# A change to a kernel

A Trainium2 kernel in Tile. Each change is traced through the code before it is run; then its result is given, and at the end why.

## The inputs

From the reference program:

~~~python
D_MODEL = 1024
BATCH = 1
SEQ = 512
DEPTH = 1
N_META = 16
BLOCK_Q = 128
EPS = 1e-6
NEG_INF = -1e30
SSM_WIDTH = D_MODEL // 2
SSM_GROUP = 16
SSM_GROUPS = SSM_WIDTH // SSM_GROUP
SSM_STATE = 64
DT_MIN = 1e-3
DT_MAX = 1e-1
ATT_HEADS = 4
QK_DIM = 64
V_DIM = 2 * QK_DIM
ATT_WIDTH = ATT_HEADS * V_DIM
QK_COLS = ATT_HEADS * 2 * QK_DIM
IN_COLS = SSM_WIDTH + 2 * QK_COLS + ATT_WIDTH + 2 * D_MODEL
SPLITS = (SSM_WIDTH,
          SSM_WIDTH + QK_COLS,
          SSM_WIDTH + 2 * QK_COLS,
          SSM_WIDTH + 2 * QK_COLS + ATT_WIDTH,
          SSM_WIDTH + 2 * QK_COLS + ATT_WIDTH + D_MODEL)
D_FF = ((8 * D_MODEL // 3 + 127) // 128) * 128
CONV_W = 3
DEPTH_2 = 2
CHUNK = 64
D_MIX = D_MODEL
GROUP_W = D_MIX // 4
NORM_EPS = 1e-6
MASK_VALUE = -1e30
GATE_FLOOR = 1e-20
A_KERNEL = 31
B_HEADS = 4
B_DK = GROUP_W // B_HEADS
B_DV = GROUP_W // B_HEADS
C_HEADS = 4
C_HEADDIM = GROUP_W // C_HEADS
C_GROUPS = 2
C_STATE = 128
C_CONV = 4
D_HEADS = 4
D_Q_RANK = 256
def setup_inputs(seed=0):
    out = dict(first_inputs(seed))
    for name, value in second_inputs(seed + 1).items():
        if name != "x":
            out[name + "_2"] = value
    return out
def setup_inputs(seed=0):
    import zlib
    import numpy as np
    out = dict(_drawn_inputs(seed))
    spreads = {}
    factors = {'ssm_a_re': 8.0,
     'ssm_a_im': 2.803,
     'ssm_log_dt': 2.808,
     'ssm_b_re': 3.942,
     'ssm_b_im': 3.935,
     'ssm_c_re': 3.981,
     'ssm_c_im': 3.941,
     'ssm_glu_b': 8.0,
     'q_norm_g': 4.218,
     'k_norm_g': 4.335,
     'subln_g': 3.981,
     'conv_b': 6.959,
     'post_norm_g_2': 3.042,
     'a_dw_b_2': 4.817,
     'a_ln_g_2': 8.0,
     'a_ln_b_2': 8.0,
     'a_pw_b_2': 5.95,
     'b_norm_g_2': 6.365,
     'c_norm_g_2': 3.848,
     'd_qa_g_2': 8.0,
     'd_kva_g_2': 8.0}
    for name, (base, spread) in spreads.items():
        noise = np.random.default_rng([zlib.crc32(name.encode()), seed]).standard_normal(out[name].shape)
        drawn = base * np.exp(spread * noise) if base else spread * noise
        out[name] = jnp.asarray(drawn.astype(out[name].dtype))
    for name, factor in factors.items():
        out[name] = (out[name] * factor).astype(out[name].dtype)
    return out
~~~

## The kernel

This version passes the check below. Parts that the changes do not touch are left out, as marked.

~~~python
from contextlib import ExitStack
import numpy as np
import concourse.bass as bass
import concourse.tile as tile
from concourse import mybir
F32 = mybir.dt.float32
F32R = mybir.dt.float32r
I32 = mybir.dt.int32
AF = mybir.ActivationFunctionType
ALU = mybir.AluOpType
AX = mybir.AxisListType
T = 528
HT = 264
NM = 16
S = 512
GW = 1024
# ... lines 17 to 23 stand in the diff
def rev(x):
    return reversed(list(enumerate(x)))
class Layout:
    def __init__(self):
        self.off = {}
        self.n = 0
    def add(self, name, w):
        self.off[name] = (self.n, w)
        self.n += w
def _cols(v):
    v = np.asarray(v)
    return np.ascontiguousarray(v.reshape(-1, 128).T)
def vec_parts(d):
    parts = []
    def put(name, a):
        a = np.asarray(a, np.float32)
        parts.append((name, a.reshape(128, -1)))
    put("n1g", _cols(d["norm1_g"][0]))
    put("n2g", _cols(d["norm2_g"][0]))
    put("qg", np.tile(d["q_norm_g"][0], 2))
    put("kg", np.tile(d["k_norm_g"][0], 2))
    put("slg", d["subln_g"][0])
    put("glub", _cols(d["ssm_glu_b"][0]))
    put("cw", np.stack([_cols(d["conv_w"][0][k]) for k in range(3)], 1))
# ... lines 48 to 53 left out
    dd = d["ssm_d"][0].reshape(16, 32).T
# ... lines 55 to 87 left out
def big_consts():
    q = np.arange(128)[:, None]
    c = np.arange(T)[None, :]
# ... lines 91 to 93 left out
def const_parts():
# ... lines 95 to 99 left out
    qm = np.arange(128)[:, None]
    km = np.arange(16)[None, :]
    dm = (qm - km).astype(np.float32)
    put("distm", np.where(dm >= 0, dm, np.float32(2.56e32)))
# ... lines 104 to 106 left out
    dm = np.zeros((128, 2, 16))
    for p in range(32):
        dm[p, p // 16, p % 16] = 1.0
    put("dmask", dm)
# ... lines 111 to 129 left out
OFF2 = dict(a_val=0, a_glu=256, a_gate=512, b_q=768, b_f=1024, b_i=1280, b_gate=1536, c_xbc=1792, c_dt=2560,
# ... lines 131 to 136 left out
def blk(W, ks, c0, c1):
    n = c1 - c0
    w = W[ks[0] * 128:(ks[-1] + 1) * 128, c0:c1]
    return w.reshape(len(ks), 128, n).transpose(1, 0, 2).reshape(128, len(ks) * n)
# ... lines 141 to 143 left out
def weight_order():
# ... lines 145 to 157 left out
    for n in range(8):
        o.append(("wo", n))
# ... lines 160 to 164 left out
    for l in range(2):
# ... lines 166 to 168 left out
        f("b_f", 2), f("b_q", 2), f("kvm", 2), f("d_cq", 2), f("b_i", 2)
# ... lines 170 to 176 left out
        for n in range(8):
            o.append(("out2t" if l else "out2", (l, n)))
    return o
def pack_weights(d, order):
    gs = []
    k8 = list(range(8))
    for kind, i in order:
        if kind == "u":
            g = blk(d["w_in"][0], [2 * i, 2 * i + 1], 0, 512)
        elif kind == "in":
            g = blk(d["w_in"][0], k8, i * 128, i * 128 + 128)
        elif kind == "glu":
            g = blk(d["ssm_glu_w"][0], [0, 1, 2, 3], i * 256, i * 256 + 256)
        elif kind == "so":
            g = np.concatenate([blk(d["w_ssm_out"][0], [0, 1, 2, 3], i * 128, i * 128 + 128),
                                blk(d["w_att_out"][0], [0, 1, 2, 3], i * 128, i * 128 + 128)], 1)
        elif kind == "wo":
            g = blk(d["w_o"][0], k8, i * 128, i * 128 + 128)
        elif kind == "up":
            g = blk(d["w_up"][0], k8, i * 128, i * 128 + 128)
        elif kind == "dn":
            a, b, n = i
            g = blk(d["w_down"][0], list(range(a, b)), n * 128, n * 128 + 128)
        elif kind == "in2":
# ... lines 201 to 213 left out
        elif kind == "sm":
# ... lines 215 to 226 left out
        elif kind == "pw":
            g = blk(d["a_pw_w_2"][i], [0, 1], 0, 256)
        elif kind == "out2":
            l, n = i
            g = blk(d["w_out_2"][l], k8, n * 128, n * 128 + 128)
        elif kind == "out2t":
# ... lines 233 to 240 left out
def pack(d):
# ... lines 242 to 245 left out
    xT = np.ascontiguousarray(h.T.reshape(8, 128, T))
# ... lines 247 to 262 left out
class Build:
# ... lines 264 to 267 left out
    def __init__(self, ctx, tc, ap, dbg=None):
# ... lines 269 to 272 left out
        self.vl, self.cl = layouts()
        ec = ctx.enter_context
        self.cp = ec(tc.tile_pool(name="cp", bufs=1))
        self.up = ec(tc.tile_pool(name="up", bufs=1))
        self.wp = ec(tc.tile_pool(name="wp", bufs=4))
        self.sp = ec(tc.tile_pool(name="sp", bufs=4))
        self.dp = ec(tc.tile_pool(name="dp", bufs=1, space=bass.MemoryType.DRAM))
        self.pp = ec(tc.tile_pool(name="pp", bufs=1, space=bass.MemoryType.PSUM))
        self.free_units = list(range(self.NU))
        self.owner = {}
        self.nid = 0
        self.worder = weight_order()
        self.wq = []
        self.tasks = []
        self.wnext = 0
    def chain(self):
        first = []
        def mm(**kw):
            i = self.nc.tensor.matmul(**kw)
            if first:
                self.tc.keep_in_program_order(i)
            first.append(i)
        return mm
    def uid(self, s):
# ... lines 297 to 305 stand in the diff
        return t
    def free(self, *ts):
        for t in ts:
            i = self.owner.pop(id(t))[0]
            self.free_units.append(i)
    def psum(self, tag, bufs):
        return self.pp.tile([128, 512], F32, tag=tag, name=self.uid(tag), bufs=bufs)
    def pj(self):
        return self.psum("pj", 3)
    def sA(self):
        return self.psum("sA", 2)
    def sB(self):
        return self.psum("sB", 2)
    def so(self):
        return self.psum("so", 1)
    def small(self, w, dt=F32, tag=None, bufs=None):
        kw = {} if bufs is None else {"bufs": bufs}
        return self.sp.tile([128, w], dt, tag=tag or f"s{w}", name=self.uid("s"), **kw)
    def const(self, shape, nm, dt=F32):
        return self.cp.tile(shape, dt, tag=nm, name=nm)
    def v(self, name, a=0, b=None):
        o, w = self.vl.off[name]
        return self.vec[:, o + a:o + (w if b is None else b)]
    def c(self, name, a=0, b=None):
        o, w = self.cl.off[name]
        return self.cst[:, o + a:o + (w if b is None else b)]
# ... lines 332 to 340 left out
    def pump(self):
        for g in list(self.tasks):
            if next(g, self) is self:
                self.tasks.remove(g)
    def drain(self):
        while self.tasks:
            self.pump()
    def _fetch(self, ahead=HP):
        nc = self.nc
        i = self.wnext
        self.wnext += 1
        kind, a = self.worder[i]
        n = GW
        if kind == "dn":
            n = (a[1] - a[0]) * 128
        elif kind == "pw" or kind == "sm" and a[1] == 0:
            n = 512
        with self.tc.high_priority(offset=ahead):
            raw = self.wp.tile([128, GW], F32, tag="wr", name=self.uid("wr"), bufs=3)
            h = self.wp.tile([128, GW], F32R, tag="wh", name=self.uid("wh"))
            l = self.wp.tile([128, GW], F32R, tag="wl", name=self.uid("wl"))
            cs = [slice(0, n)] if i else [slice(0, 512), slice(512, GW)]
            for c in cs:
                nc.sync.dma_start(out=raw[:, c], in_=self.ap["wst"][i, :, c])
            eng = nc.gpsimd if self.lpool(i, kind, a) else nc.vector
            for c in cs:
                nc.scalar.activation(out=h[:, c], in_=raw[:, c], func=AF.Copy)
                eng.tensor_tensor(out=l[:, c], in0=raw[:, c], in1=h.bitcast(F32)[:, c], op=ALU.subtract)
        self.wq.append((self.worder[i], h, l))
# ... lines 370 to 380 stand in the diff
        k, h, l = self.wq.pop(0)
        assert k == key, (k, key)
        return h, l
    def mm3(self, out, wh, wl, w0, M, nk, xs, sl, kstep=128, mid=False):
        mm = self.nc.tensor.matmul
        for k in range(nk):
            if mid and k == nk // 2:
                self.pump()
            a = wh[:, w0 + k * kstep:w0 + k * kstep + M]
            b = wl[:, w0 + k * kstep:w0 + k * kstep + M]
            xh, xl = xs[k]
            mm(out=out, lhsT=a, rhs=xh[:, sl], start=k == 0, stop=False)
            mm(out=out, lhsT=a, rhs=xl[:, sl], start=False, stop=False)
            mm(out=out, lhsT=b, rhs=xh[:, sl], start=False, stop=k == nk - 1)
    def projh(self, w, w0, nk, xs, kstep=128, halves=H1, mid=False):
        for sl in halves:
            if mid and sl.start > NM:
                self.tick()
            p = self.pj()[:, :sl.stop - sl.start]
            self.mm3(p, w[0], w[1], w0, 128, nk, xs, sl, kstep)
            yield sl, p
    def split(self, src, n0=0, n1=T):
        nc = self.nc
        xh = self.unit(F32R, "xh")
        xl = self.unit(F32R, "xl")
        nc.scalar.activation(out=xh[:, n0:n1], in_=src, func=AF.Copy)
        nc.vector.tensor_tensor(out=xl[:, n0:n1], in0=src, in1=xh.bitcast(F32)[:, n0:n1], op=ALU.subtract)
        return xh, xl
    def split_scale(self, src, scale, xh, xl):
        self.nc.scalar.activation(out=xh, in_=src, func=AF.Copy, scale=scale)
# ... lines 411 to 419 left out
    def rsq(self, ss, scale, eps, w, add=None):
        V = self.nc.vector
        P = ss.shape[0]
        m, y, t, h = (self.small(w, tag=f"rq{w}", bufs=8)[:P] for _ in range(4))
        if add is None:
# ... lines 425 to 428 left out
        V.tensor_scalar(out=ti, in0=m.bitcast(I32), scalar1=1, scalar2=None, op0=ALU.arith_shift_right)
        V.tensor_scalar(out=yi, in0=ti, scalar1=-1.0, scalar2=float(0x5f3759df), op0=ALU.mult, op1=ALU.add)
        V.tensor_scalar(out=h, in0=m, scalar1=-0.5, scalar2=None, op0=ALU.mult)
# ... lines 432 to 438 left out
    def ns_add(self, st, n, src, hs, eng):
        nc = self.nc
        if n == 0:
            nc.scalar.activation(out=st["A"][:, hs], in_=src, func=AF.Square)
        else:
            s = self.unit()
            nc.scalar.activation(out=s[:, hs], in_=src, func=AF.Square)
# ... lines 446 to 471 left out
    def split_g(self, xn, n, x, g, hs):
        xh, xl = xn[n]
# ... lines 474 to 503 left out
    def u_stage(self):
        nc = self.nc
        V = nc.vector
        mm = nc.tensor.matmul
        g = self.v("n1g")
        full = slice(0, T)
# ... lines 510 to 516 left out
        ws = [self.weights(("u", j)) for j in range(4)]
        self.tc.keep_in_program_order(nc.sync.dma_start(out=self.u_lam[:, :256], in_=self.ap["s5p"][:, 1024:1280]))
        self.tc.keep_in_program_order(nc.sync.dma_start(out=self.dist, in_=self.ap["big"]))
        for k in range(8):
# ... lines 521 to 526 left out
            for (n, hf), p in zip(tiles, ps):
                sl = slice(hf * HT, hf * HT + HT)
                c = slice((k % 2) * 512 + n * 128, (k % 2) * 512 + n * 128 + 128)
                h, lo = ws[k // 2][0][:, c], ws[k // 2][1][:, c]
# ... lines 531 to 544 left out
        for (n, hf), p in zip(tiles, ps):
# ... lines 546 to 549 left out
        self.xn = xg
        return U
    def range_red(self, y, k, x, shift, sp=None):
        V = self.nc.vector
# ... lines 554 to 558 left out
        if sp is None:
# ... lines 560 to 562 left out
        V.tensor_scalar(out=k, in0=k, scalar1=MAG, scalar2=None, op0=ALU.add)
        V.tensor_scalar(out=k, in0=k, scalar1=-MAG, scalar2=None, op0=ALU.add)
        V.scalar_tensor_tensor(out=y, in0=k, scalar=-C1, in1=x, op0=ALU.mult, op1=ALU.add)
        V.scalar_tensor_tensor(out=y, in0=k, scalar=-C2, in1=y, op0=ALU.mult, op1=ALU.add)
        V.scalar_tensor_tensor(out=y, in0=k, scalar=-C3, in1=y, op0=ALU.mult, op1=ALU.add)
        if sp is None:
# ... lines 569 to 571 left out
        V.tensor_scalar(out=y, in0=y, scalar1=3.1415925, scalar2=-3.1415925, op0=ALU.min, op1=ALU.max)
# ... lines 573 to 585 left out
        V = nc.vector
# ... lines 587 to 605 left out
        V.tensor_mul(out=ar, in0=are, in1=dt)
        V.tensor_mul(out=th, in0=aim, in1=dt)
# ... lines 608 to 620 left out
        V.tensor_mul(out=L[:, 1], in0=cs, in1=mag.unsqueeze(1).to_broadcast([128, 2, 16]))
# ... lines 622 to 624 left out
        V.tensor_mul(out=ta, in0=L[:, 2], in1=L[:, 1])
        V.tensor_sub(out=L[:, 3, 0], in0=ta[:, 0], in1=ta[:, 1])
        V.tensor_mul(out=tb[:, 0], in0=L[:, 2, 0], in1=L[:, 1, 1])
        V.tensor_mul(out=tb[:, 1], in0=L[:, 2, 1], in1=L[:, 1, 0])
        V.tensor_add(out=L[:, 3, 1], in0=tb[:, 0], in1=tb[:, 1])
# ... lines 630 to 632 left out
        V.tensor_mul(out=r4, in0=mag, in1=mag)
        V.tensor_mul(out=r4, in0=r4, in1=r4)
# ... lines 635 to 644 left out
        V.tensor_mul(out=t1, in0=are, in1=are)
        V.tensor_mul(out=t2, in0=aim, in1=aim)
        V.tensor_add(out=den, in0=t1, in1=t2)
        V.reciprocal(out=den, in_=den)
        V.tensor_scalar(out=nre, in0=LR[:, 1], scalar1=-1.0, scalar2=None, op0=ALU.add)
        V.tensor_mul(out=t1, in0=nre, in1=are)
        V.tensor_mul(out=t2, in0=LI[:, 1], in1=aim)
        V.tensor_add(out=t1, in0=t1, in1=t2)
        V.tensor_mul(out=fr, in0=t1, in1=den)
        V.tensor_mul(out=t1, in0=LI[:, 1], in1=are)
        V.tensor_mul(out=t2, in0=nre, in1=aim)
        V.tensor_sub(out=t1, in0=t1, in1=t2)
        V.tensor_mul(out=fi, in0=t1, in1=den)
# ... lines 658 to 670 left out
        V.tensor_mul(out=w1, in0=br, in1=frb)
        V.tensor_mul(out=w2, in0=bi, in1=fib)
        V.tensor_sub(out=bbr, in0=w1, in1=w2)
        V.tensor_mul(out=w1, in0=bi, in1=frb)
        V.tensor_mul(out=w2, in0=br, in1=fib)
        V.tensor_add(out=bbi, in0=w1, in1=w2)
# ... lines 677 to 682 left out
        V.tensor_tensor(out=dmv, in0=self.c("dmask").unsqueeze(1).to_broadcast([128, 16, 32]),
                        in1=self.v("sd").unsqueeze(2).to_broadcast([128, 16, 32]), op=ALU.mult)
# ... lines 685 to 693 left out
    def s5_prep(self, q):
        nc = self.nc
        V, G = nc.vector, nc.gpsimd
# ... lines 697 to 704 left out
        nc.scalar.activation(out=ct[:, :, :32], in_=ca, func=AF.Copy)
        nc.scalar.activation(out=stt[:, :, :32], in_=sa, func=AF.Copy)
# ... lines 707 to 719 left out
        def outer(dst, j0, br, bi, neg):
# ... lines 721 to 724 left out
            for t, (x1, x2, op) in zip(dst, (((lr, b_r), (li, b_i), 0), ((lr, b_i), (li, b_r), 1))):
# ... lines 726 to 744 left out
        for src in (Pr, Pi):
# ... lines 746 to 749 left out
            nc.scalar.activation(out=t[:, :512], in_=p, func=AF.Copy)
# ... lines 751 to 759 left out
        V.tensor_tensor(out=Ks, in0=p[:, :128], in1=self.dmv[:, pr].rearrange("p a c -> p (a c)"), op=ALU.add)
# ... lines 761 to 782 left out
    def s5_main(self, q, U, st):
        nc = self.nc
        V, G = nc.vector, nc.gpsimd
# ... lines 786 to 814 left out
        V.tensor_tensor(out=w(m[0], 0), in0=w(Zr, 0), in1=w(CT, 0), op=ALU.mult)
        G.tensor_tensor(out=w(m[1], 0), in0=w(Zi, 0), in1=w(ST, 0), op=ALU.mult)
        V.tensor_tensor(out=w(Zr, 0), in0=w(Zr, 0), in1=w(ST, 0), op=ALU.mult)
        G.tensor_tensor(out=w(Zi, 0), in0=w(Zi, 0), in1=w(CT, 0), op=ALU.mult)
        Sr, Si = CT, ST
        V.tensor_tensor(out=w(Sr, 1), in0=w(m[0], 0), in1=w(m[1], 0), op=ALU.subtract)
        V.tensor_tensor(out=w(Si, 1), in0=w(Zr, 0), in1=w(Zi, 0), op=ALU.add)
# ... lines 822 to 828 left out
        for a in range(2):
            p = self.sA()
            for kk in range(2):
# ... lines 832 to 834 left out
                ws = slice(k * 128, k * 128 + 128)
                nc.tensor.matmul(out=o, lhsT=st["Tz"][:, ws], rhs=U[:, cs], start=True, stop=False)
                nc.tensor.matmul(out=o, lhsT=st["Or"][:, ws], rhs=Sr[:, cs], start=False, stop=False)
                nc.tensor.matmul(out=o, lhsT=st["Oi"][:, ws], rhs=Si[:, cs], start=False, stop=True)
            nc.scalar.activation(out=ys[:, a * HT:a * HT + HT], in_=p[:, :HT], func=AF.Copy)
# ... lines 840 to 855 left out
    def s5_proj(self, w, w0, xs, kstep):
        for hf in range(2):
            p = self.pj()[:, :2 * (T // 4 - 2)]
# ... lines 859 to 861 left out
        xs = []
        for k in range(4):
            y = self.ycs[k]
            with self.tc.issue_after(self.last):
                self.nc.scalar.activation(out=y, in_=y, func=AF.Gelu_apprx_tanh)
            xs.append(self.split(y))
        self.hb = self.const([128, 4], "s_hb")
        self.nc.vector.tensor_scalar(out=self.hb, in0=self.v("glub"), scalar1=0.5, scalar2=None, op0=ALU.mult)
        return xs
    def glu(self, n, w, xs):
        t = self.unit()
        for hf, p in self.s5_proj(w, (n % 2) * 128, xs, 256):
            self.nc.scalar.activation(out=self.ph(t)[:, 2 * hf:2 * hf + 2], in_=p.rearrange("p (j c) -> p j c", j=2), func=AF.Tanh,
                                      bias=self.hb[:, n:n + 1], scale=0.5)
        self.nc.vector.scalar_tensor_tensor(out=self.ph(t), in0=self.ph(t), scalar=1.0, in1=self.ph(self.ycs[n]), op0=ALU.add, op1=ALU.mult)
        xh, xl = self.unit(F32R, "xh"), self.unit(F32R, "xl")
        tv, hv, lv = (self.ph(x) for x in (t, xh, xl))
        self.nc.scalar.activation(out=hv, in_=tv, func=AF.Copy, scale=0.5)
        self.nc.vector.scalar_tensor_tensor(out=lv, in0=tv, scalar=0.5, in1=hv.bitcast(F32), op0=ALU.mult, op1=ALU.subtract)
        self.free(t, self.ycs[n])
        return xh, xl
    def evac(self, f, w, hs):
        for sl, p in self.projh(w, 0, 8, self.xn, halves=hs, mid=True):
            self.nc.vector.tensor_tensor(out=f[:, sl], in0=p, in1=self.r[:, sl], op=ALU.mult)
# ... lines 886 to 902 stand in the diff
        yield
        dst[i] = p
    def k_parts(self, f):
        nc = self.nc
        ks = []
        for j in range(2):
            a, b = (slice(o * 64, o * 64 + 64) for o in (j, 1 - j))
            t = self.unit(F32R, "ks")
            nc.scalar.activation(out=t[a], in_=f[a], func=AF.Copy)
            nc.gpsimd.tensor_tensor(out=t[b], in0=f[a], in1=t[a].bitcast(F32), op=ALU.subtract)
            ks.append(t)
        return ks
    def q_parts(self, f):
        nc = self.nc
        qs = []
        lo = self.unit(F32R, "ql")
        for j in range(2):
            a, b = (slice(o * 64, o * 64 + 64) for o in (j, 1 - j))
            t = self.unit(F32R, "qq")
            nc.scalar.activation(out=t[a, :S], in_=f[a, NM:], func=AF.Copy)
            nc.scalar.activation(out=t[b, :S], in_=f[a, NM:], func=AF.Copy)
            nc.gpsimd.tensor_tensor(out=lo[a, :S], in0=f[a, NM:], in1=t[a, :S].bitcast(F32), op=ALU.subtract)
            qs.append(t)
# ... lines 926 to 928 left out
        V = nc.vector
# ... lines 930 to 932 left out
        V.tensor_tensor(out=t, in0=lv[:, :, 0], in1=lv[:, :, 1], op=ALU.mult)
        e = self.const([128, 2], "le")
        V.tensor_reduce(out=e, in_=t, axis=AX.X, op=ALU.add)
        nc.scalar.activation(out=e, in_=e, func=AF.Exp)
        self.nlam = self.const([128, 1], "nlam")
        V.tensor_sub(out=self.nlam, in0=e[:, 1:2], in1=e[:, 0:1])
        V.tensor_scalar(out=self.nlam, in0=self.nlam, scalar1=-0.2, scalar2=None, op0=ALU.add)
# ... lines 940 to 944 left out
        V.tensor_scalar(out=self.qg, in0=self.v("qg"), scalar1=0.125, scalar2=None, op0=ALU.mult)
        self.slg = self.const([128, 1], "slgs")
        V.tensor_scalar(out=self.slg, in0=self.v("slg"), scalar1=1.0 - 0.2, scalar2=None, op0=ALU.mult)
    def v_fill(self, w, i):
        f = self.unit()
        self.evac(f, w, H1)
        self.spawn(self.v_tokens(f, i))
    def v_tokens(self, f, i):
# ... lines 953 to 957 left out
        nc.scalar.activation(out=vt[:, :512], in_=pt, func=AF.Copy)
# ... lines 959 to 963 left out
    def attention_meta(self):
        nc = self.nc
        V = nc.vector
        yield
        pp = [self.sB() for _ in range(2)]
        for h in range(4):
            for j in range(2):
                sl = slice(j * 64, j * 64 + 64)
                nc.tensor.matmul(out=pp[j][:16, h * 16:h * 16 + 16], lhsT=self.qm[sl, h], rhs=self.km[sl, h],
# ... lines 973 to 979 left out
        V.tensor_reduce(out=mx, in_=s3, axis=AX.X, op=ALU.max)
        V.tensor_tensor(out=s3, in0=s3, in1=mx.unsqueeze(2).to_broadcast([16, 8, 16]), op=ALU.subtract)
        nc.scalar.activation(out=s[:16, :128], in_=s[:16, :128], func=AF.Exp)
        V.tensor_reduce(out=mx, in_=s3, axis=AX.X, op=ALU.add)
        V.reciprocal(out=mx, in_=mx)
        m2 = mx.rearrange("p (h j) -> p h j", j=2)
        V.tensor_scalar(out=m2[:, :, 1], in0=m2[:, :, 1], scalar1=self.nlam[:16], scalar2=None, op0=ALU.mult)
        V.tensor_tensor(out=s3, in0=s3, in1=mx.unsqueeze(2).to_broadcast([16, 8, 16]), op=ALU.mult)
        w = s[:16, 128:192].rearrange("p (h k) -> p h k", h=4)
        V.tensor_tensor(out=w, in0=s4[:, :, 0], in1=s4[:, :, 1], op=ALU.add)
# ... lines 990 to 993 left out
        V.tensor_copy(out=s[:16, 192:256], in_=pt[:16, :64])
# ... lines 995 to 1001 left out
        nc.scalar.activation(out=sq[:16, :512], in_=po[:16], func=AF.Square)
        V.tensor_reduce(out=ss, in_=sq[:16, :512].rearrange("p (h d) -> p h d", h=4), axis=AX.X, op=ALU.add)
        r = self.rsq(ss, 1.0 / 128, EPS, 4)
        V.tensor_tensor(out=sq[:16, :512].rearrange("p (h d) -> p h d", h=4), in0=po[:16].rearrange("p (h d) -> p h d", h=4),
                        in1=r.unsqueeze(2).to_broadcast([16, 4, 128]), op=ALU.mult)
# ... lines 1007 to 1011 left out
        V.tensor_copy(out=self.om, in_=pt[:, :64])
# ... lines 1013 to 1015 left out
    def meta_out(self, h):
        xh, xl = self.yatt[h]
        self.split_scale(self.om[:, h * 16:h * 16 + 16], self.slg, xh[:, :NM], xl[:, :NM])
    def attention_head(self, h, qs, ks):
        nc = self.nc
        V = nc.vector
        while qs[h] is None or ks[h] is None or self.vts[h] is None or (h and h - 1 not in self.heads_scored):
            yield
        q, k, vt = qs[h], ks[h], self.vts[h]
# ... lines 1025 to 1031 left out
        def scores(i):
# ... lines 1033 to 1039 left out
            for n, c in enumerate(cs):
# ... lines 1041 to 1046 left out
                for j in range(2):
                    m = mx[:, 8 + j:9 + j] if n else mc[j]
                    V.tensor_tensor_reduce(out=pj[i, j][:, c], in0=p[j][:, :c.stop - c.start],
                                           in1=bias[:, T - W + c.start:T - W + c.stop], scale=-1.0,
# ... lines 1051 to 1062 left out
        def weights(i):
# ... lines 1064 to 1070 left out
            nc.scalar.activation(out=wt[:, :(i + 1) * 128], in_=pt[:, :(i + 1) * 128], func=AF.Copy)
# ... lines 1072 to 1096 left out
        s = self.unit()
        ss = self.small(8, tag="ass", bufs=2)
        nc.scalar.activation(out=s[:, :S], in_=po, func=AF.Square)
        V.tensor_reduce(out=ss[:, :4], in_=s[:, :S].rearrange("p (i d) -> p i d", i=4), axis=AX.X, op=ALU.add)
        V.tensor_tensor(out=ss[:, 4:], in0=sm[:, :4], in1=sm[:, :4], op=ALU.mult)
        V.tensor_scalar(out=ss[:, 4:], in0=ss[:, 4:], scalar1=EPS, scalar2=None, op0=ALU.mult)
        r = self.rsq(ss[:, :4], 1.0 / 128, None, 4, add=ss[:, 4:])
        V.tensor_tensor(out=s[:, :S].rearrange("p (i d) -> p i d", i=4), in0=po.rearrange("p (i d) -> p i d", i=4),
                        in1=r.unsqueeze(2).to_broadcast([128, 4, 128]), op=ALU.mult)
        yield
        yield
        pt = self.sB()
        self.transposes(pt, lambda j: s[:, j * 128:j * 128 + 128])
        self.yatt[h] = xh, xl = self.unit(F32R, "xh"), self.unit(F32R, "xl")
        self.split_scale(pt, self.slg, xh[:, NM:], xl[:, NM:])
        self.free(s)
        self.heads_done.append(h)
        if self.om is not None:
            self.meta_out(h)
    def block1(self):
        nc = self.nc
        V, G = nc.vector, nc.gpsimd
        self.setup()
        U = self.u_stage()
# ... lines 1121 to 1126 stand in the diff
        self.yatt = [None] * 4
        s5 = [self.s5_task(q, U[q]) for q in range(4)]
        next(s5[0])
        self.spawn(s5[0])
        self.step = 0
        def tick():
            self.step += 1
            if self.step in self.S5_STARTS:
                self.spawn(s5[self.S5_STARTS.index(self.step) + 1])
            self.pump()
        self.tick = tick
        for n in range(4):
            self.qk_fill(self.weights(("in", 8 + n)), self.v("kg"), ks, self.km, n)
            tick()
            self.qk_fill(self.weights(("in", 4 + n)), self.qg, qs, self.qm, n)
            tick()
            self.v_fill(self.weights(("in", 12 + n)), n)
            self.spawn(self.attention_head(n, qs, ks))
            tick()
        self.spawn(self.attention_meta())
# ... lines 1147 to 1152 stand in the diff
            tick()
        for n in range(self.GLU_AT):
            gate_fill(n)
        self.free(self.u_bb, self.u_c, *self.u_s5, *self.cta)
        xs = self.glu_in()
        for n in range(self.GLU_AT, self.GLU_AT + 2):
            gate_fill(n)
        yssm = []
        for n in range(4):
            if n % 2 == 0:
                w = self.weights(("glu", n // 2))
            yssm.append(self.glu(n, w, xs))
            if n % 2:
                tick()
        for x in xs:
            self.free(*x)
        for n in range(self.GLU_AT + 2, 16):
            gate_fill(n)
        for x in self.xn:
            self.free(*x)
        self.drain()
        self.free(self.r, self.dist, self.vm)
        self.hT = [self.unit(F32, "hT") for _ in range(8)]
# ... lines 1176 to 1180 left out
        for n in range(8):
            w = self.weights(("so", n))
            g, ta = gss[n], gas[n]
            for i, p in self.s5_proj(w, 0, yssm, 128):
                gv = g.rearrange("p (c h i) -> p h c i", h=2, i=2)[:, i, T0 // 4:]
                V.scalar_tensor_tensor(out=gv, in0=gv, scalar=1.0, in1=p.rearrange("p (i c) -> p c i", i=2)[:, T0 // 4 - 2:],
                                       op0=ALU.add, op1=ALU.mult)
            for sl, p in self.projh(w, 512, 4, yatt, halves=HG):
                V.scalar_tensor_tensor(out=ta[:, sl], in0=ta[:, sl], scalar=1.0, in1=p, op0=ALU.add, op1=ALU.mult)
            G.tensor_tensor(out=g[:, T0:], in0=g[:, T0:], in1=ta[:, T0:], op=ALU.add)
            xh, xl = self.unit(F32R, "xh"), self.unit(F32R, "xl")
            self.split_scale(g[:, T0:], 0.5, xh[:, T0:], xl[:, T0:])
            mixed.append((xh, xl))
            self.dump("mixed2", g[:, T0:], lambda d: d[n * 128:(n + 1) * 128, T0:])
# ... lines 1195 to 1198 left out
        xn = self.xn_new()
        for n in range(8):
            w = self.weights(("wo", n))
            for sl, p in self.projh(w, 0, 8, mixed, halves=HG):
                V.tensor_tensor(out=self.hT[n][:, sl], in0=self.hT[n][:, sl], in1=p, op=ALU.add)
            x = self.hT[n][:, T0:]
            self.split_g(xn, n, x, self.v("n2g"), slice(T0, T))
            self.ns_add(st, n, x, slice(T0, T), G)
        self.ln_exp_table()
        for n in range(8):
            self.dump("h1", self.hT[n][:, T0:], lambda d: d[n * 128:(n + 1) * 128, T0:])
# ... lines 1210 to 1212 left out
        self.ffn(xn, st)
    def ffn_conv(self, t, s):
        nc = self.nc
        V = nc.vector
        cw = self.v("cw").rearrange("p (k t) -> p k t", k=3)
        c = self.unit()
        V.tensor_scalar(out=c[:, :S], in0=s[:, 16:T], scalar1=cw[:, 2, t:t + 1], scalar2=self.v("cb", t, t + 1),
# ... lines 1220 to 1226 left out
    def ffn(self, xn, st):
        nc = self.nc
        V, G = nc.vector, nc.gpsimd
        r = st["R"]
        for a, b in FFN_PARTS:
            acts = []
            for t in range(a, b):
                w = self.weights(("up", t))
                ps = list(self.projh(w, 0, 8, xn, halves=HG))
                if t == 0:
                    self.ns_finish(st, slice(T0, T))
# ... lines 1238 to 1241 left out
                G.tensor_tensor(out=c[:, :S], in0=c[:, :S], in1=r[:, NM:], op=ALU.mult)
                w = self.weights(("up", 22 + t))
                pb = self.pj()
                self.mm3(pb, w[0], w[1], 0, 128, 8, xn, slice(NM, T))
# ... lines 1246 to 1249 left out
            if last:
                for x in xn:
# ... lines 1252 to 1254 left out
                self.xn = self.xn_new()
            for n in range(8):
# ... lines 1257 to 1259 left out
                x = self.hT[n][:, NM:]
                V.tensor_tensor(out=x, in0=x, in1=p, op=ALU.add)
                if last:
                    self.split_g(self.xn, n, x, self.v("preg0"), slice(0, S))
# ... lines 1264 to 1269 left out
        V = nc.vector
# ... lines 1271 to 1279 left out
        V.tensor_copy(out=ang, in_=pos[:, :S])
        V.tensor_scalar(out=ang, in0=ang, scalar1=self.c("invf"), scalar2=None, op0=ALU.mult)
# ... lines 1282 to 1313 left out
    def fm(self, l, nm, i):
        w = self.weights(("in2", (l, nm, i)))
        p = self.pj()
        self.mm3(p, w[0], w[1], 0, 128, 8, self.xn, slice(0, S), mid=True)
        return p
    def tm(self, l, nm, N=256):
        mm = self.nc.tensor.matmul
        ws = [self.weights(("in2", (l, nm, i))) for i in range(2)]
        for b in range(2):
            p = self.pj()
            for u in range(2):
# ... lines 1325 to 1328 left out
                for k in range(8):
                    c = slice((k % 4) * 256, (k % 4) * 256 + N)
                    h, lo = ws[k // 4][0][:, c], ws[k // 4][1][:, c]
                    xh, xl = self.xn[k]
# ... lines 1333 to 1339 left out
    def conf_conv(self, l, ths):
        nc = self.nc
        V, G = nc.vector, nc.gpsimd
        for i in range(2):
            while ths[i] is None:
# ... lines 1345 to 1350 left out
            nc.scalar.activation(out=e[:, n0:S], in_=th[:, :S - n0], func=AF.Copy, scale=aw[:, i, 30 - n0:31 - n0])
            rest = list(range(n0 + 1, 31))
            for o in range(1, n0):
                V.scalar_tensor_tensor(out=c[:, o:S], in0=th[:, :S - o], scalar=aw[:, i, 30 - o:31 - o], in1=c[:, o:S],
                                       op0=ALU.mult, op1=ALU.add)
                if o % self.TAPS == 0:
                    if rest:
                        k = rest.pop(0)
                        t = self.unit()
                        nc.scalar.activation(out=t[:, :S - k], in_=th[:, :S - k], func=AF.Copy, scale=aw[:, i, 30 - k:31 - k])
# ... lines 1361 to 1369 left out
    def conf_rest(self, l):
# ... lines 1371 to 1378 left out
        for b in range(2):
# ... lines 1380 to 1388 left out
            nc.scalar.activation(out=ln[b][:, :S], in_=pt, func=AF.Copy)
# ... lines 1390 to 1544 left out
    def hgrn_score(self, D, X, li, m):
# ... lines 1546 to 1548 left out
        if 1 < m < 64:
            p = self.sB()
            for w in range(4):
                ws = slice(w * 128, w * 128 + 128)
                mm(out=p[:, ws], lhsT=a[:, ws], rhs=c[:, ws], start=True, stop=True)
# ... lines 1554 to 1562 left out
        for w in range(4):
            for hh, sl in rev(hs):
                if m == 1:
                    ws = slice(w * 128, w * 128 + 128)
                    chain(out=p[hh][:, ws], lhsT=a[sl, ws], rhs=c[sl, ws], start=True, stop=True)
# ... lines 1568 to 1570 left out
        for hh in range(2):
# ... lines 1572 to 1574 left out
            else:
                nc.scalar.activation(out=self.v4(D[hh])[0:64, :, 64:128],
                                     in_=p[hh][:64, :256].rearrange("p (w t) -> p w t", w=4), func=AF.Copy)
    def hgrn_task(self, l, i, q_, k_, b_):
# ... lines 1579 to 1613 left out
        nc.scalar.activation(out=kt[:, :384], in_=pt[:, :384], func=AF.Copy)
# ... lines 1615 to 1648 left out
        nc.scalar.activation(out=s[:, :S], in_=po, func=AF.Square)
# ... lines 1650 to 1680 left out
    def ssd_dt(self, l, m):
# ... lines 1682 to 1712 left out
        nc.scalar.activation(out=self.hsel, in_=js[:, 4:8], func=AF.Copy)
# ... lines 1714 to 1718 left out
        nc.scalar.activation(out=bd[:16, :S], in_=m[:16, :S], func=AF.Copy)
# ... lines 1720 to 1744 left out
    def ssd_group(self, l, g):
# ... lines 1746 to 1748 left out
        while self.dtt is None:
# ... lines 1750 to 1774 left out
        nc.scalar.activation(out=bt[:, :384], in_=pt[:, :384], func=AF.Copy, scale=0.25)
# ... lines 1776 to 1824 left out
        nc.scalar.activation(out=s[:, :S], in_=y[:, :S], func=AF.Square)
# ... lines 1826 to 1836 left out
    def tok_norm(self, src, n, w, scale):
# ... lines 1838 to 1841 left out
        for b in range(2):
            v = src[b][:, :S].rearrange("p (u c) -> p u c", u=2)[:, :, :w]
            sv = s[:, :2 * w].rearrange("p (u c) -> p u c", u=2)
            nc.scalar.activation(out=sv, in_=v, func=AF.Square)
# ... lines 1846 to 1857 left out
    def mla_kv(self, l, m):
        nc = self.nc
        V, G = nc.vector, nc.gpsimd
        ks = [self.unit(F32, "mk") for _ in range(4)]
# ... lines 1862 to 1874 left out
        for h in range(4):
            if h % 2:
                V.tensor_copy(out=ks[h][64:96, :S], in_=pk[:32])
            else:
                nc.scalar.activation(out=ks[h][64:96, :S], in_=pk[:32], func=AF.Copy)
        self.xk = self.lora(m, 0, self.v(f"kvag{l}"))
        self.free(*m)
        self.mks = ks
# ... lines 1883 to 1890 left out
    def mla_proj(self, w0, w1):
# ... lines 1892 to 1895 left out
        ks, xk, xq = self.mks, self.xk, self.xq
        qs = [self.unit(F32, "mq") for _ in range(4)]
        for t in range(2):
            p = self.pj()
            self.mm3(p, w0[0], w0[1], t * 128, 128, 2, xq, slice(0, S), kstep=256)
            for hh in range(2):
                nc.scalar.activation(out=qs[t * 2 + hh][:64, :S], in_=p[hh * 64:hh * 64 + 64], func=AF.Copy, scale=SC)
            self.pump()
        pr = self.pj()
        self.mm3(pr, w1[0], w1[1], 0, 128, 2, xq, slice(0, S))
        px = self.pj()
        self.mm3(px, w1[0], w1[1], 256, 128, 2, xq, slice(0, S))
        for x in xq:
            self.free(*x)
        ro, t = self.unit(), self.unit()
        V.tensor_tensor(out=ro[:, :S], in0=pr, in1=self.cosT, op=ALU.mult)
        V.tensor_tensor(out=t[:, :S], in0=px, in1=self.sinT, op=ALU.mult)
        G.tensor_tensor(out=ro[:, :S], in0=ro[:, :S], in1=t[:, :S], op=ALU.add)
        for h in range(4):
            nc.scalar.activation(out=qs[h][64:96, :S], in_=ro[h * 32:h * 32 + 32, :S], func=AF.Copy, scale=SC)
        self.free(ro, t)
        self.pump()
        for t in range(2):
# ... lines 1919 to 1925 stand in the diff
            p = self.pj()
            for u in range(2):
                j = t * 2 + u
                o = p[:, u * 256:u * 256 + 256]
                sl = slice(j * 128, j * 128 + 128)
                wh, wl = w1[0][:, 768:1024], w1[1][:, 768:1024]
                mm(out=o, lhsT=xk[0][:, sl], rhs=wh, start=True, stop=False)
                mm(out=o, lhsT=xk[0][:, sl], rhs=wl, start=False, stop=False)
                mm(out=o, lhsT=xk[1][:, sl], rhs=wh, start=False, stop=True)
            v = self.unit(F32, "mv")
            nc.scalar.activation(out=v[:, :S], in_=p, func=AF.Copy)
            vt.append(v)
        self.free(*xk)
        self.pump()
        return qs, ks, vt
    def mla_attend(self, l, qs, ks, vt):
        nc = self.nc
        V, G = nc.vector, nc.gpsimd
        mm = nc.tensor.matmul
        ys = [self.unit(F32, "yd") for _ in range(2)]
        st = {}
        def score(i, h):
            W = 128 * (i + 1)
# ... lines 1949 to 1951 left out
            mm(out=p[:, :W], lhsT=qs[h][:96, i * 128:i * 128 + 128], rhs=ks[h][:96, :W], start=True, stop=True)
# ... lines 1953 to 1958 left out
        def turn(i, h):
# ... lines 1960 to 1966 left out
            else:
                nc.scalar.activation(out=wt[:, :W], in_=pt[:, :W], func=AF.Copy)
# ... lines 1969 to 1988 left out
        for n in range(19):
# ... lines 1990 to 1995 left out
            if n == 15:
                self.free(*qs, *ks)
# ... lines 1998 to 2009 left out
    def layer(self, l):
        nc = self.nc
        V, G = nc.vector, nc.gpsimd
        x = [h[:, NM:] for h in self.hT]
# ... lines 2014 to 2020 left out
        if l:
            ps = self.lead
            self.rt, self.rth = self.ns_tok(st)
        else:
            ps = []
            for nm, i in (("b_f", 0), ("b_f", 1), ("b_q", 0)):
                ps.append(self.fm(l, nm, i))
                if not i and nm == "b_f":
# ... lines 2029 to 2038 left out
        def copy(p, b, n=256):
            u = self.unit()
            for j in range(2):
                c = slice(j * 256, j * 256 + n)
                nc.scalar.activation(out=u[:, c], in_=p[:, c], func=AF.Copy, scale=self.rt[:, 2 * b + j:2 * b + j + 1])
# ... lines 2044 to 2052 left out
        q1 = self.zr(self.fm(l, "b_q", 1))
# ... lines 2054 to 2102 left out
        while self.xa is None:
            self.pump()
        self.conf_out(l, w)
        for xx in self.xn:
# ... lines 2107 to 2118 left out
        def out2(n, w, hs):
# ... lines 2120 to 2126 left out
                mm(out=p, lhsT=a, rhs=xh[:, hs], start=q == 0, stop=False)
                mm(out=p, lhsT=a, rhs=xl[:, hs], start=False, stop=False)
                mm(out=p, lhsT=b, rhs=xh[:, hs], start=False, stop=q == 7)
            nc.scalar.activation(out=os[n][:, hs], in_=p, func=AF.Copy, scale=pg[:, n:n + 1])
            self.ns_add(st, n, p, hs, V)
        for n in range(5):
            out2(n, self.weights(("out2", (l, n))), slice(0, S))
        self.ln_exp_table()
        ws = [self.weights(("out2", (l, n))) for n in range(5, 8)]
        self.st = self.ns_new()
        self.xn = self.xn_new()
        for hs in H2:
            for n in range(5, 8):
                out2(n, ws[n - 5], hs)
            r = self.ns_finish(st, hs)
            for n in range(8):
                o = os[n][:, hs]
                V.tensor_tensor(out=o, in0=o, in1=r[:, hs], op=ALU.mult)
                E = G if n % 3 == 0 else V
                E.tensor_tensor(out=x[n][:, hs], in0=x[n][:, hs], in1=o, op=ALU.add)
                self.split_g(self.xn, n, x[n][:, hs], self.v("preg1"), hs)
            for n in range(8):
                self.ns_add(self.st, n, x[n][:, hs], hs, V if n % 2 else G)
        ws = [self.weights(("in2", (1, nm, i))) for nm, i in (("b_f", 0), ("b_f", 1), ("b_q", 0))]
# ... lines 2151 to 2163 stand in the diff
        for xx in ys:
            self.free(*xx)
        self.ns_free(st)
        self.free(*os)
    def out2_tok(self, x):
        nc = self.nc
        V = nc.vector
        mm = nc.tensor.matmul
        pg = [self.unit(F32, "pg") for _ in range(2)]
        for f in range(2):
            nc.scalar.dma_start(out=pg[f][:, :S], in_=self.ap["pgr"][:, f * 512:f * 512 + 512])
        xt = [[self.unit(F32, "xt") for _ in range(2)] for _ in range(4)]
        o = [[self.unit(F32, "po") for _ in range(2)] for _ in range(4)]
        ss = [self.small(4, tag="o2s", bufs=4) for _ in range(4)]
        def part(p, w, n, j, c0, c1, start, stop):
            for q in range(2):
                k = OUT2T[n % 4][q]
                c = slice(q * 512 + c0, q * 512 + c1)
                xh, xl = (u[:, j * 128:j * 128 + 128] for u in self.ys[k])
                mm(out=p, lhsT=xh, rhs=w[0][:, c], start=start and q == 0, stop=False)
                mm(out=p, lhsT=xh, rhs=w[1][:, c], start=False, stop=False)
                mm(out=p, lhsT=xl, rhs=w[0][:, c], start=False, stop=stop and q == 1)
        def evac(p, f, j, c0, c1, a):
            s = self.unit()
            nc.scalar.activation(out=s[:, c0:c1], in_=p, func=AF.Square, accum_out=a)
            self.free(s)
            V.tensor_tensor(out=o[j][f][:, c0:c1], in0=p, in1=pg[f][:, c0:c1], op=ALU.mult)
        ps = [self.pj(), self.pj(), self.pj(), self.so()]
        for n in range(4):
            w = self.weights(("out2t", (1, n)))
# ... lines 2194 to 2196 left out
            for j in (n % 2 * 2, n % 2 * 2 + 1):
                pt = self.sB()
                self.transposes(pt, lambda t: x[f * 4 + t][:, j * 128:j * 128 + 128])
                nc.scalar.activation(out=xt[j][f][:, :S], in_=pt, func=AF.Copy)
        self.ln_exp_table()
        for j in range(4):
            t = ss[j]
            evac(ps[j], 0, j, 0, S, t[:, 0:1])
            V.tensor_scalar(out=t[:, 2:3], in0=t[:, 0:1], scalar1=1.0 / 1024, scalar2=EPS, op0=ALU.mult, op1=ALU.add)
        ws = [self.weights(("out2t", (1, n))) for n in range(4, 8)]
        for j in range(4):
            t = ss[j]
            cs = [(0, S)] if j < 3 else [(0, 256), (256, S)]
            for c0, c1 in cs:
                p = self.sA()[:, :c1 - c0]
                for n in range(4):
                    part(p, ws[n], n, j, c0, c1, n == 0, n == 3)
                evac(p, 1, j, c0, c1, t[:, 1:2])
# ... lines 2215 to 2224 left out
def set_units(X):
    seen = {}
    for a, b in X.values():
        seen[id(a)] = a
        seen[id(b)] = b
    return list(seen.values())
# ... lines 2231 to 2237 left out
def kernel(**inputs):
    import concourse.bacc as bacc
    from concourse.bass_utils import run_bass_kernel_spmd
# ... lines 2241 to 2243 left out
    for name in _INS:
        a = packed[name]
        arrays[f"in_{name}"] = a
        ap[name] = nc.dram_tensor(f"in_{name}", a.shape, mybir.dt.from_np(a.dtype), kind="ExternalInput").ap()
    ap["out"] = nc.dram_tensor("out", (4, 128, 1024), F32, kind="ExternalOutput").ap()
# ... lines 2249 to 2253 left out
~~~

## The check

Each version is built for the chip and then run in the instruction-level simulator with its race detector on. The run must end, and the outputs must be finite and agree with the reference within bounds. A version can fail by a data race, a semaphore race, a deadlock, NaN or inf, wrong values, a read of memory that it has not written, or a refusal by the build. The simulator fills memory that was never written with NaN and refuses most reads of bytes that still belong to an earlier tile. Tile gives a tile its slot at its first write; tiles of one tag take their slots in the order in which the code first writes them, while other ready work may be reordered; a deadlock over slots is found when the kernel is built. The race detector takes semaphore waits and drains, with what follows from them, as order. Queue order serves between TensorE's matmuls and transposes, except in the row-tile case below; on another engine it does not order a compute instruction's write after an earlier compute instruction's read, whatever the distance. It also counts as data races, when nothing orders them, two engines on one PSUM bank and 32-partition quadrant, reads included; two matmuls from different row tiles of one tiling mode into one bank and quadrant; and two Pool instructions in which different Q7 cores both read or both write the same 16 partitions, the cores being counted from each operand's start partition. A wait on an engine's compute instruction covers its earlier compute instructions. Most reads of SBUF or PSUM bytes last written under another tensor's name are refused, padding included.

## Change 1, to the kernel above

~~~diff
--- before.py
+++ after.py
@@ -17,7 +17,7 @@
 NQ = 4
 EPS = 1e-6
 H1 = [slice(0, 272), slice(272, T)]
-T0 = 12
+T0 = 14
 NZ = 3
 HG = [slice(T0, 272), slice(272, T)]
 H2 = [slice(0, 256), slice(256, S)]
@@ -297,9 +297,6 @@
         self.nid += 1
         return f"{s}{self.nid}"
     def unit(self, dt=F32, nm="u"):
-        if not self.free_units:
-            import collections, re
-            print('UNITS', collections.Counter(re.sub(r'\d+$', '', x[2]) for x in self.owner.values()))
         i = self.free_units.pop(0)
         t = self.up.tile([128, T], dt, tag=f"u{i}", name=self.uid(nm))
         self.owner[id(t)] = (i, t, nm)
@@ -370,11 +367,11 @@
     def lpool(self, i, kind, a):
         if kind == "u":
             return a % 2
-        if kind in ("out2", "out2t", "wo") or kind == "in2" and a[1] in ("b_f", "b_q"):
+        if kind in ("out2", "out2t", "wo") or kind == "in2" and a[1] == "b_f":
             return False
         if kind == "dn" and a[1] == 22:
             return False
-        return i >= 16 or i % 2 == 1
+        return i >= 16 or i % 2 == 0
     def weights(self, key):
         while len(self.wq) < 4 and self.wnext < len(self.worder):
             self._fetch()
@@ -886,17 +883,20 @@
     def qk_fill(self, w, g, dst, dm, i):
         f = self.unit(F32, "qk")
         s = self.unit()
-        self.evac(f, w, H1)
-        self.nc.scalar.activation(out=s, in_=f, func=AF.Square)
+        hs = HG if dm is self.qm else H1
+        c = slice(hs[0].start, T)
+        self.evac(f, w, hs)
+        self.nc.scalar.activation(out=s[:, c], in_=f[:, c], func=AF.Square)
         self.spawn(self.qk_norm(f, s, g, dst, dm, i))
     def qk_norm(self, f, s, g, dst, dm, i):
         yield
-        for sl in H1:
+        for sl in HG if dm is self.qm else H1:
             pn = self.sB()[:, :sl.stop - sl.start]
             self.nc.tensor.matmul(out=pn, lhsT=self.c("b64"), rhs=s[:, sl], start=True, stop=True)
             self.rsqrt(pn, s[:, sl], self.eps6)
             self.nc.vector.scalar_tensor_tensor(out=f[:, sl], in0=f[:, sl], scalar=g, in1=s[:, sl], op0=ALU.mult, op1=ALU.mult)
-        self.nc.gpsimd.tensor_copy(out=dm[:, i], in_=f[:, :NM])
+        c = slice(T0 if dm is self.qm else 0, NM)
+        self.nc.gpsimd.tensor_copy(out=dm[:, i, c], in_=f[:, c])
         self.free(s)
         p = self.k_parts(f) if dm is self.km else self.q_parts(f)
         self.free(f)
@@ -1121,6 +1121,7 @@
         self.lam_setup()
         self.vm = self.unit(F32, "vm")
         self.qm, self.km = self.const([128, 4, NM], "qm"), self.const([128, 4, NM], "km")
+        G.memset(self.qm, 0.0)
         self.ycs = [None] * 4
         self.heads_done, self.heads_scored, self.om = [], set(), None
         qs, ks, self.vts = [None] * 4, [None] * 4, [None] * 4
@@ -1147,6 +1148,7 @@
         gates = []
         def gate_fill(n):
             t = self.unit(F32, "gs")
+            G.memset(t[:, T0 // 4 * 4:T0], 0.0)
             self.evac(t, self.weights(("in", 16 + n)), HG)
             self.last = nc.scalar.activation(out=t[:, T0:], in_=t[:, T0:], func=AF.Tanh, scale=0.5).ins
             gates.append(t)
@@ -1919,7 +1921,7 @@
             p = self.pj()
             self.mm3(p, w1[0], w1[1], 512 + t * 128, 128, 1, [xk], slice(0, S))
             nc.scalar.activation(out=ks[t * 2][:64, :S], in_=p[0:64], func=AF.Copy)
-            V.tensor_copy(out=ks[t * 2 + 1][:64, :S], in_=p[64:128])
+            nc.scalar.activation(out=ks[t * 2 + 1][:64, :S], in_=p[64:128], func=AF.Copy)
         self.pump()
         vt = []
         for t in range(2):
@@ -2151,13 +2153,16 @@
         self.lead = [self.pj(), self.pj(), self.so()]
         mm = nc.tensor.matmul
         for hs in H2:
-            for k in range(8):
-                xh, xl = self.xn[k]
-                c = slice(k * 128, k * 128 + 128)
-                for w, p in zip(ws, self.lead):
-                    mm(out=p[:, hs], lhsT=w[0][:, c], rhs=xh[:, hs], start=k == 0, stop=False)
-                    mm(out=p[:, hs], lhsT=w[0][:, c], rhs=xl[:, hs], start=False, stop=False)
-                    mm(out=p[:, hs], lhsT=w[1][:, c], rhs=xh[:, hs], start=False, stop=k == 7)
+            for a in range(2):
+                for k in range(8):
+                    xh, xl = self.xn[k]
+                    c = slice(k * 128, k * 128 + 128)
+                    for w, p in zip(ws, self.lead):
+                        if a == 0:
+                            mm(out=p[:, hs], lhsT=w[0][:, c], rhs=xh[:, hs], start=k == 0, stop=False)
+                        else:
+                            mm(out=p[:, hs], lhsT=w[0][:, c], rhs=xl[:, hs], start=False, stop=False)
+                            mm(out=p[:, hs], lhsT=w[1][:, c], rhs=xh[:, hs], start=False, stop=k == 7)
             self.ns_finish(self.st, hs)
         for n in range(8):
             self.dump(f"x{l}", x[n], lambda d: d[n * 128:n * 128 + 128])
~~~

### Trace

1. The hunks.
- H1: `T0` 12 to 14; `HG` becomes 14:272 and 272:528. Touches `gs` gate tiles, `mixed`, `hT`, `xn` of the `wo` loop, `T0 // 4`.
- H2: removes a debug print in `unit`; no instruction.
- H3: `lpool` moves the `wl` subtract between VectorE and GpSimd (`b_q` to GpSimd; parity for i < 16 flipped). Tags `wr`, `wh`, `wl`.
- H4: `qk_fill`/`qk_norm` use `HG` for q; units `f`, `s`, tags `pj`, `sB`, `qm[:, i, 14:16]`.
- H5: GpSimd memset of `qm`, [128, 4, 16].
- H6: GpSimd memset of `t[:, 12:14]` in `gate_fill`.
- H7: the copy of `p[64:128]` into `ks[t*2+1][:64]` moves from VectorE to ScalarE.
- H8: the `lead` matmuls (two `pj`, one `so`) are reordered, hi×hi first.

2. H1, is column 14 early enough? The FFN conv has `CONV_W = 3` and its printed tap reads `s[:, 16:T]` with `cw[:, 2]`. The other two taps are left out. A causal width of 3 reaches back from column 16 to column 14, so 14:528 is the range with an effect on the output. With `halves=HG` the pieces are 258 and 256 columns wide, each within a 512-column `pj` tile.

3. H1, operand starts. `mixed` is F32R and is written at `xh[:, T0:]`, then read as `xh[:, sl]` from element 14, byte 56, count 258. The Trainium skill, SBUF — State Buffer, asks that an operand start at a multiple of its element size; 56 is a multiple of 4. On further alignment for float32r matmul operands the Trainium skill does not say. Start and count are both even. The PSUM side `self.pj()[:, :258]` starts at byte 0 of its bank. The printed lines give no refusal.

4. H1, the `so` loop. `T0 // 4` is 3 for both 12 and 14. `g.rearrange("p (c h i) -> p h c i", h=2, i=2)` has c = 132 and column = 4c + 2h + i. The slice `[:, i, 3:]` starts at column 12 for h = 0 and at column 14 for h = 1, with 129 values of c.
- `s5_proj` gives `p` of width 2·(132 − 2) = 260; `[:, 3 - 2:]` leaves 129 values of c. The shapes agree and are unchanged.
- Are columns 12 and 13 of `g` unwritten now that `evac` starts at 14? `G.memset(t[:, T0 // 4 * 4:T0], 0.0)` writes 12:14 under the same tile name before the read. That line covers them.
- The product lands in `g[:, 12:14]` and goes no further: the next reader is `G.tensor_tensor(out=g[:, T0:], ...)`.
- `ta` is read only on `HG`, which `evac` and the Tanh wrote.

5. H6, neighbours and slot. The memset is now the first write of the tile `gs`, so it takes slot `u{i}` and must follow the release of the earlier tile of that tag. `unit` pops only freed indices, whose accesses were traced earlier in the program, so the wait points backward. On GpSimd its neighbours include the `_fetch` subtracts, raised by `high_priority`, and work of the tasks that `tick` pumps. A cycle would need an access of the old tile to depend on the memset; those accesses are earlier in program order and do not read `t`. The memset bytes 48:56 are disjoint from the VectorE write at 14:272. In this memset each Q7 core writes its own 16 partitions, from partition 0.

6. H4, the q path by hand, n = 0. `evac` writes `f[:, 14:272]` and `f[:, 272:528]`, reading `xn` and `r` on a subset of what `H1` reads. Square reads `f[:, 14:528]` and writes `s[:, 14:528]`. In `qk_norm` the matmul reads `s[:, 14:272]` into `pn` of 258 columns, then 272:528 into 256; `rsqrt` and the scaling stay within `sl`. The copy takes `f[:, 14:16]` into `qm[:, 0, 14:16]`. `q_parts` reads only `f[a, NM:]`; its last lines (926 to 928) are left out. For n = 3 the destination is `qm[:, 3, 14:16]`, within bounds. The k path has `c = slice(0, T)` and `slice(0, NM)`, the same bytes as before.

7. H5, who writes `qm[:, h, 0:14]`? `attention_meta` reads `lhsT=self.qm[sl, h]`, all 16 columns. `G.memset(self.qm, 0.0)` writes the whole tile first. Queries 0 to 13 become zero, their scores are the bias alone, the max subtraction leaves one entry at exp(0) = 1, and the reciprocal is finite. The output rows are combinations of v, normalised by `self.rsq(ss, 1.0 / 128, EPS, 4)`, finite owing to `EPS`. They reach `yatt[:, :16]`, of which `projh(w, 512, 4, yatt, halves=HG)` reads 14 onward. Each query is its own output row, so rows 14 and 15 are unaffected.

8. H5, memset against the later GpSimd copy into `qm`. The Trainium skill, GPSIMD Engine Reference, warns that consecutive Pool instructions are no barrier between Q7 cores. Both instructions start at partition 0 over 128 partitions, so core k writes partitions 16k to 16k+15 in both. Tile records the write-after-write on the tile and the TensorE read after both writes.

9. H3. The subtract reads `raw` and `h`, both SBUF, both from partition 0, legal on either engine; both branches already write the F32R `l`. `kind == "u"` returns before the parity line. Trip i = 4 now goes to GpSimd, i = 5 to VectorE, i ≥ 16 to GpSimd unless excluded. Slot counts (`wr` 3, `wh` and `wl` 4) and the fetch order are unchanged. Tile derives the waits from the accesses.

10. H7. ScalarE reads PSUM partitions 64:128 and writes SBUF partitions 0:64. The same form stands in `mla_proj`: `in_=p[hh * 64:hh * 64 + 64]` into `qs[..][:64, :S]`. One engine now reads the whole of `p`, which removes a second reader from the bank.

11. H8, accumulation flags. The Trainium skill, PSUM — Partial Sum Buffer, states that a first matmul clears the written-bits of its bank, not the data, and that matmuls complete in program order. The three `lead` tiles are separate banks.
- hs = 0:256: a = 0, k = 0 carries `start=True` once per bank; k = 1 to 7 add; a = 1 adds 16 more terms; the last one, at k = 7, carries `stop`. That makes 24 terms per bank, as before.
- hs = 256:512: the new `start=True` clears the bits after the first half is finished; its data stay readable.
Only the summation order changes. All three `ws` were already live throughout the loop.

12. Left out: how `hT` is filled (1176 to 1180), the FFN lines 1220 to 1226 and 1238 to 1241, and `ns_finish`. A fixed column 12 in them cannot be checked. The printed call of `ns_finish` in `ffn` passes `slice(T0, T)`, and `projh` there takes `HG`.

13. Weighing. No printed line leads to a fault. The riskiest new accesses are the read of `g[:, 12:14]` in the `so` loop, closed by the memset in `gate_fill`, and the full read of `qm`, closed by `G.memset(self.qm, 0.0)`. The remaining risks are a builder rule on float32r operands at byte 56 with 258 columns and an unseen read below column 14. The version is expected to pass.

Verdict before the run: it passes the check (chance of passing: 77 in 100).

### Result

The version passed the check.

## Why change 1 passed

A near version read memory that it had not written, or went out of bounds:

~~~text
RuntimeError: Attempt to read data for sbuf tensor gs413_2354 (id: 330) accessed memory that's potentially conflicting with
  - u356_2056 (line 304, 
~~~

From that version to this one:

~~~diff
--- before.py
+++ after.py
@@ -298,7 +298,4 @@
         return f"{s}{self.nid}"
     def unit(self, dt=F32, nm="u"):
-        if not self.free_units:
-            import collections, re
-            print('UNITS', collections.Counter(re.sub(r'\d+$', '', x[2]) for x in self.owner.values()))
         i = self.free_units.pop(0)
         t = self.up.tile([128, T], dt, tag=f"u{i}", name=self.uid(nm))
@@ -1152,4 +1149,5 @@
         def gate_fill(n):
             t = self.unit(F32, "gs")
+            G.memset(t[:, T0 // 4 * 4:T0], 0.0)
             self.evac(t, self.weights(("in", 16 + n)), HG)
             self.last = nc.scalar.activation(out=t[:, T0:], in_=t[:, T0:], func=AF.Tanh, scale=0.5).ins
~~~

The riskiest place is the `so` loop. With `T0 = 14`, `HG` starts at column 14, so `evac` and the Tanh in `gate_fill` write `t[:, 14:528]` only. The reader `g.rearrange("p (c h i) -> p h c i", h=2, i=2)[:, i, T0 // 4:]` still starts at c = 3, since 14 // 4 = 3. Column = 4c + 2h + i, so h = 0 reads columns 12 and 13, and `in0=gv` makes this a read. The line `G.memset(t[:, T0 // 4 * 4:T0], 0.0)` writes 12:14 under the tile's own name first. At `T0 = 12`, `evac` itself began at column 12 and covered them.

The near version lacks that memset. Its message refuses a read of `gs413_2354`, a `gs` gate tile, as conflicting with `u356_2056`, likely an earlier tile on the same unit slot. The message, as far as it is shown, names neither instruction nor columns. The one instruction that the passing version adds writes only columns 12 and 13 of each `gs` tile, and with it the refusal is gone, so the refused read took in those columns; the only printed reader of them is `gv` in the `so` loop. The rule comes from the check's statement and the message: most reads of bytes last written under another tensor's name are refused. By the printed code those two columns go no further, since the next reader takes `g[:, T0:]`; their effect on a chip is not run.

The trace in hindsight. The forecast was right. Step 4 decided it: 528 / 4 = 132, 132 − 3 = 129, `p` 260 wide, first columns 12 and 14, and the memset covering 12:14. The near version's refusal on a `gs` tile bears this out. Steps 2, 6 and 12 rested on left-out lines (the other conv taps, the end of `q_parts`, the fill of `hT`, `ns_finish`). The pass settles, for the build and simulator only, both open doubts: float32r operands at byte 56 with 258 columns are accepted, and no unseen line makes a read of unwritten columns below 14 that the simulator refuses. A version without `G.memset(self.qm, 0.0)`, step 7's closing line, is not run.

To carry over. When the first written column of a tile moves, recompute the first column of every reader whose start is derived by integer division, such as `T0 // 4` on a view grouped by four. Keep the columns between the rounded-down start and the new start out of the read, or write them under that tile's name before it: most reads of bytes last written under another tensor's name are refused.
